# A change to a kernel

A Trainium2 kernel in raw Bass. Each change is traced through the code before it is run; then its result is given, and at the end why.

## The inputs

From the reference program:

~~~python
D_MODEL = 1024
BATCH = 1
SEQ = 512
DEPTH = 2
D_CONV = D_MODEL
CONV_WIDTH = 3
RET_HEADS = 4
RET_QK_DIM = 128
RET_V_DIM = 256
RET_QK = RET_HEADS * RET_QK_DIM
RET_V = RET_HEADS * RET_V_DIM
CHUNK = 128
ROPE_BASE = 10000.0
D_FF = 4 * D_MODEL
EPS = 1e-6
MAX_START = 1024
IN_SIZES = (D_CONV, D_CONV, D_CONV, RET_QK, RET_QK, RET_V, RET_V, D_MODEL, D_MODEL)
D_IN = 3 * D_CONV + 2 * RET_QK + 2 * RET_V + 2 * D_MODEL
DEPTH_2 = 1
MEM_LEN = 256
NSA_HEADS = 8
NSA_KV_HEADS = 2
NSA_HEAD_DIM = 64
NSA_REP = NSA_HEADS // NSA_KV_HEADS
CMP_BLOCK = 32
CMP_STRIDE = 16
SEL_BLOCK = 64
N_SELECT = 16
WINDOW = 512
Q_BLOCK = 128
NSA_WIDTH = NSA_HEADS * NSA_HEAD_DIM
KV_WIDTH = NSA_KV_HEADS * NSA_HEAD_DIM
GMLP_WIDTH = 256
GMLP_GROUPS = 4
GMLP_CHUNK = 128
CONV_WIDTH_2 = 256
CONV_TAPS = 31
MIX_WIDTH = NSA_WIDTH + GMLP_WIDTH + CONV_WIDTH_2
IN_WIDTH = sum(IN_SPLITS)
XATTN_HEADS = 4
XATTN_HEAD_DIM = D_MODEL // XATTN_HEADS
D_FF_2 = 2816
FFN_CONV_TAPS = 3
NEG_INF = -1e30
def setup_inputs(seed=0):
    out = dict(first_inputs(seed))
    for name, value in second_inputs(seed + 1).items():
        if name != "x":
            out[name + "_2"] = value
    return out
def setup_inputs(seed=0):
    import zlib
    import numpy as np
    out = dict(_drawn_inputs(seed))
    spreads = {}
    factors = {'ret_norm': 6.43,
     'mix_norm_g_2': 3.499,
     'gmlp_ln_g_2': 8.0,
     'gmlp_ln_b_2': 8.0,
     'gmlp_bs_2': 8.0,
     'conv_dw_b_2': 3.565,
     'conv_ln_g_2': 6.051,
     'conv_ln_b_2': 7.83,
     'mix_out_g_2': 3.609,
     'xattn_norm_g_2': 8.0,
     'mem_norm_g_2': 8.0,
     'ffn_norm_g_2': 4.938,
     'ffn_dw_b_2': 4.994,
     'final_norm_g_2': 2.913}
    for name, (base, spread) in spreads.items():
        noise = np.random.default_rng([zlib.crc32(name.encode()), seed]).standard_normal(out[name].shape)
        drawn = base * np.exp(spread * noise) if base else spread * noise
        out[name] = __import__('jax').numpy.asarray(drawn.astype(out[name].dtype))
    for name, factor in factors.items():
        out[name] = (out[name] * factor).astype(out[name].dtype)
    return out
~~~

## The kernel

This version passes the check below. Parts that the changes do not touch are left out, as marked.

~~~python
from contextlib import ExitStack
import numpy as np
import concourse.bass as bass
from concourse import mybir
F32 = mybir.dt.float32
F32R = mybir.dt.float32r
I32 = mybir.dt.int32
BF16 = mybir.dt.bfloat16
ALU = mybir.AluOpType
ACT = mybir.ActivationFunctionType
AX = mybir.AxisListType.X
P = 128
T = 512
D = 1024
KB = D // P
NC = T // P
LAYERS = 2
HEADS = 4
DV = 256
# ... lines 20 to 27 left out
VV, QK, CC, CU, CB, G, GA, CONV, GB, RET, WO = 0, 8, 16, 24, 32, 40, 48, 56, 64, 72, 80
UP0, UP1, DN0, UP2, DN1, UP3, DN2, DN3 = 88, 96, 104, 112, 120, 128, 136, 144
UNITS = 152
LAYER_SPLITS = 72
LAYER_SRC = 48
W_IN_COL = {QK: 3 * D, VV: 4 * D, CC: D, CU: 2 * D, CB: 0, G: 5 * D, GA: 6 * D, GB: 7 * D}
U2 = LAYERS * UNITS
NSA_HEADS, NSA_KV, HD, REP = 8, 2, 64, 4
CMP_BLOCK, CMP_STRIDE = 32, 16
N_CMP = (T - CMP_BLOCK) // CMP_STRIDE + 1
TAPS, FFN_TAPS = 31, 3
MEM = 256
XH = 4
F2 = 2816
FB = F2 // P
KV0 = NSA_HEADS * HD
GATES = 3 * NSA_HEADS
# ... lines 45 to 53 stand in the diff
OUT = MV + KB
XQ = OUT + KB
XO = XQ + KB
FFN = XO + KB
GROUPS = [(0, 8), (8, 8), (16, FB - 16)]
# ... lines 59 to 61 left out
UP_UNITS = [(UPG[n] + 2 * i + side, b0 + i, side, n, i) for n, (b0, n_b) in enumerate(GROUPS) for i in range(n_b) for side in range(2)]
LAST_F = 4
LAST_PARTS = [(DNG[2] + LAST_F + n, LAST_F + n % LAST_F, n // LAST_F) for n in range(2 * (KB - LAST_F))]
ITS = [(c, rp) for c in reversed(range(NC)) for rp in range(REP // 2)]
STEPS2 = [(it, b, c, rp) for it, (c, rp) in enumerate(ITS) for b in range(2)]
N_STEPS = len(STEPS2)
# ... lines 68 to 74 stand in the diff
TINY = 1e-30
V1_GAINS2, V1_CONV = 0, 7 * KB
V1_RET = V1_CONV + 3 * LAYERS * KB
V1_FREQ = V1_RET + LAYERS * KB
V1_GAINS = V1_FREQ + 5
V1_END = V1_GAINS + 2 * LAYERS * KB
# ... lines 81 to 86 left out
S_AT = [(0, 0), (1, 0), (2, 0), (1, S_COLS[1])]
P_AT = [sum(S_COLS[:j]) for j in range(NC)]
def layer_stack_kernel(nc, d, out):
    ctx = ExitStack()
    with ctx:
        def sb(name, shape, dt=F32):
            return ctx.enter_context(nc.sbuf_tensor(name, shape, dt))
        def sem(name):
            return ctx.enter_context(nc.semaphore(name))
        x = sb("x", [P, KB * T])
        raw = [sb(f"raw{i}", [P, KB, P]) for i in range(2)]
        wh = [sb(f"wh{i}", [P, KB, P], F32R) for i in range(4)]
        wl = [sb(f"wl{i}", [P, KB, P], F32R) for i in range(4)]
        with nc.sbuf_tensor("a_f32", [P, 2 * KB * T], F32) as a_f32:
            af = a_f32
        ah, al = sb("ah", [P, KB * T], F32R), sb("al", [P, KB * T], F32R)
# ... lines 103 to 105 left out
        with nc.sbuf_tensor("c_f32", [P, 2 * KB * T], F32) as c_f32:
            cf = c_f32
# ... lines 108 to 122 left out
        gates = sb("gates", [P, NC, GATES])
# ... lines 124 to 130 left out
        rstd = sb("rstd", [P, T])
        tmp = [sb(f"tmp{i}", [P, T]) for i in range(2)]
        tmp2 = sb("tmp2", [P, T])
        ident = sb("ident", [P, P])
# ... lines 135 to 139 left out
        rstd_tok = sb("rstd_tok", [P, NC])
# ... lines 141 to 144 left out
        inv_freq, inv_turn, turn, turn_pi, pi_under = (vectors1[:, V1_FREQ + i:V1_FREQ + i + 1] for i in range(5))
# ... lines 146 to 155 left out
        o_at = [(t[:, at:at + T], t[:, at + T:at + 2 * T]) for t, at in ((d2, 4 * T), (d2, 6 * T), (d1, 2560), (d1, 0))]
        o_sum = d1[:, 2560 + 2 * T:2560 + 3 * T]
        v_tok = cf[:, KB * T:2 * KB * T].rearrange("p (c v) -> p c v", c=NC)
        q_t = [cf[:, f * T:(f + 1) * T] for f in range(4)]
# ... lines 160 to 165 stand in the diff
        cv_a = [cf[:, (14 + i) * T:(15 + i) * T] for i in range(2)]
        cmp_w1 = [d1[:, i * 2048:(i + 1) * 2048].rearrange("p (n j) -> p n j", j=HD) for i in range(2)]
        cmp_win = [d2[:, i * 1024:i * 1024 + CMP_BLOCK * N_CMP].rearrange("p (n b) -> p n b", b=N_CMP) for i in range(2)]
# ... lines 169 to 188 left out
        aux = ctx.enter_context(nc.psum_tensor("aux", [P, 4, T], F32))
        o_banks = ctx.enter_context(nc.psum_tensor("o_banks", [P, 2, T], F32))
        o_ps = [o_banks[:, i] for i in range(2)]
        stat_ps = aux[:, 3]
        out_ps = [aux[:, 0], aux[:, 1], aux[:, 2], unit_ps[0][:]]
        EARLY, LATE = slice(P, T), slice(0, P)
        v_ps = [[o_ps[0], o_ps[1], unit_ps[0][:], unit_ps[1][:]], [aux[:, c] for c in range(NC)]]
        ang = d2[:, 3 * T:4 * T]
        def four_k(t):
            return t[:].rearrange("p a b -> p (a b)").rearrange("p (k f) -> p k f", k=4)
        def p_buf(k):
            if k >= N_STEPS - 4:
# ... lines 201 to 206 stand in the diff
        w_hi, w_lo, mm, evac = sem("w_hi"), sem("w_lo"), sem("mm"), sem("evac")
        x_in = [sem(f"x_in{i}") for i in range(4)]
        vec_in, const_in, pos_in = sem("vec_in"), sem("const_in"), sem("pos_in")
        ones_set = sem("ones_set")
        in_src, in_hi, in_lo = sem("in_src"), sem("in_hi"), sem("in_lo")
        sq_done, ssq_src, ssq_mm, std_done = sem("sq_done"), sem("ssq_src"), sem("ssq_mm"), sem("std_done")
        ang_done, trig_done = sem("ang_done"), sem("trig_done")
        dve_step = sem("dve_step")
        qk_done, v_out, tok_done, table_in = sem("qk_done"), sem("v_out"), sem("tok_done"), sem("table_in")
        tap_done, gate_done = sem("tap_done"), sem("gate_done")
        s_done, p_done, pv_done, o_out = sem("s_done"), sem("p_done"), sem("pv_done"), sem("o_out")
        v_centred = sem("v_centred")
# ... lines 219 to 226 stand in the diff
        mem_sq, mem_rms, mem_scaled, mem_tr, mem_hi, mem_lo = (sem("mem_sq"), sem("mem_rms"), sem("mem_scaled"), sem("mem_tr"),
                                                               sem("mem_hi"), sem("mem_lo"))
        s_att, s_cmp, shift_att, shift_cmp = sem("s_att"), sem("s_cmp"), sem("shift_att"), sem("shift_cmp")
        exp_att, exp_cmp, p_ready, pc_ready = sem("exp_att"), sem("exp_cmp"), sem("p_ready"), sem("pc_ready")
        t_att, pt_ready, o_att, o_taken = sem("t_att"), sem("pt_ready"), sem("o_att"), sem("o_taken")
        cv_sum, cv_mean, cv_sqs, cv_var, cv_std, cv_n, cv_y = (sem(n) for n in ("cv_sum", "cv_mean", "cv_sqs", "cv_var", "cv_std", "cv_n", "cv_y"))
        part_src, part_sqd, part_sum, part_ms, part_std = (sem(n) for n in ("part_src", "part_sqd", "part_sum", "part_ms", "part_std"))
        src2 = sem("src2")
        mean_out = sem("mean_out")
        w_att, p_act = sem("w_att"), sem("p_act")
        xs_mm, xs_shift, x_exp, xp_ready, xt_mm, xt_copy, xo_mm = (sem(n) for n in (
            "xs_mm", "xs_shift", "x_exp", "xp_ready", "xt_mm", "xt_copy", "xo_mm"))
        ffn_src, ffn_tap, ffn_pre, ffn_silu = sem("ffn_src"), sem("ffn_tap"), sem("ffn_pre"), sem("ffn_silu")
        gained, rstd_half, fin_x = sem("gained"), sem("rstd_half"), [sem(f"fin_x{i}") for i in range(2)]
        out_st = sem("out_st")
        dve_begun, pe_begun = sem("dve_begun"), sem("pe_begun")
# ... lines 243 to 252 left out
        def _(sp):
# ... lines 254 to 259 left out
            for l in range(LAYERS):
                for f in range(KB):
                    if l or f > 1:
                        sp.wait_ge(w_lo, l * UNITS + VV + f + 1)
                    k, col = l * KB + f % 4 * 2, W_IN_COL[VV] + f // 4 * T
# ... lines 265 to 306 left out
            def load2(u, src, col, n_col=P, k0=0, n_k=KB):
                sp.wait_ge(w_lo, u + 1)
                sp.dma_start(raw[u % 2][:, 0:n_k, 0:n_col], src[:, k0:k0 + n_k, col:col + n_col]).then_inc(raw_in[u % 2], 16)
            def load_units(u0, n, src, col, step=P):
                with sp.Fori(0, n // 4) as i:
                    for j in range(4):
                        u = u0 + j
                        sp.wait_ge(w_lo, i * 4 + (u + 1))
# ... lines 315 to 321 stand in the diff
                    sp.dma_start(dst, src).then_inc(c2_in, 16)
            load_units(MK, KB, v2["wk_2"], 0)
            for m in range(KB):
                u, k, col = MV + m, m % 2 * 4, m // 2 * MEM
                sp.wait_ge(w_lo, u + 1)
                sp.dma_start(four_k(raw[u % 2]), v2["wv_2"][:, k:k + 4, col:col + MEM]).then_inc(raw_in[u % 2], 16)
            for first, name in ((OUT, "w_out_2"), (XQ, "wq_2"), (XO, "wo_2")):
                load_units(first, KB, v2[name], 0)
            def load_pairs(u0, b0, n):
                with sp.Fori(0, n // 2) as i:
                    for j in range(4):
                        u = u0 + j
                        sp.wait_ge(w_lo, i * 4 + (u + 1))
                        sp.dma_start(raw[u % 2][:], v2["up_2"][:, :, bass.ds(i * (2 * P) + ((j % 2) * F2 + (b0 + j // 2) * P), P)]).then_inc(raw_in[u % 2], 16)
            def load_down(u0, b0, n):
                with sp.Fori(0, 2) as i:
                    for j in range(4):
                        u = u0 + j
                        sp.wait_ge(w_lo, i * 4 + (u + 1))
                        sp.dma_start(raw[u % 2][:, 0:n], v2["down_2"][:, b0:b0 + n, bass.ds(i * (4 * P) + j * P, P)]).then_inc(raw_in[u % 2], 16)
# ... lines 342 to 369 left out
        def _(act):
# ... lines 371 to 400 left out
            for name, tile in (("ident", ident), ("decay", decay)):
# ... lines 402 to 405 left out
            for l in range(LAYERS):
# ... lines 407 to 416 left out
                def take_v(g):
                    for h in (2 * g, 2 * g + 1):
                        for c in range(NC):
                            act.activation(v_tok[:, c, h * DV:(h + 1) * DV], v_ps[g][c][:, (h % 2) * DV:(h % 2 + 1) * DV], ACT.Copy,
                                           scale=rstd_tok[:, c:c + 1], accum_out=v_sum[:, h, c:c + 1]).then_inc(v_out, 1)
# ... lines 422 to 494 left out
            def ahead2(u):
                act.wait_ge(mm, u + 1)
                if u + 4 < U_END:
                    split_w(u + 4, u % 4)
            def loop_ahead(u0, n, body=None):
                with act.Fori(0, n // 4) as i:
                    for j in range(4):
                        u = u0 + j
                        act.wait_ge(mm, i * 4 + (u + 1))
                        slot = u % 4
                        act.wait_ge(raw_in[u % 2], i * 32 + 16 * ((u + 4) // 2 + 1))
                        act.activation(wh[slot][:], raw[u % 2][:], ACT.Copy).then_inc(w_hi, 1)
# ... lines 507 to 513 left out
            act.activation(mem_ms[:], mem_ms[:], ACT.Sqrt, scale=1.0 / D, bias=eps[:, 0:1]).then_inc(mem_rms, 1)
            def z_gate(f, func, dst, lanes=P):
                ahead2(U2 + f)
                act.wait_ge(evac, U2 + f + 3)
                act.activation(dst, tmp[f % 2][0:lanes], func).then_inc(z_act, 1)
# ... lines 519 to 556 stand in the diff
                ahead2(U2 + Z_Q + f)
            def exp_head(k, h):
                it, b, c, rp = STEPS2[k]
                nk = (c + 1) * P
                act.wait_ge(shift_att, 2 * k + h // 2 + 1)
                act.activation(p_buf(k)[:, h, 0:nk], aux[:, h, 0:nk], ACT.Exp, bias=row[:, 4 * b, h:h + 1],
                               accum_out=row[:, 4 * b + 1, h:h + 1]).then_inc(exp_att, 1)
            def take_turn(k, n):
# ... lines 565 to 567 left out
                dst, at = (tmp[it % 2], N_CMP) if n < 0 else (pt_att[KEY_TURNS.index((k, n)) % 4], P)
                act.activation(dst[0:at, :], o_ps[j % 2][0:at, :], ACT.Copy).then_inc(pt_ready, 1)
            def weigh(k):
                it, b, c, rp = STEPS2[k]
                act.wait_ge(w_att, k + 1)
# ... lines 573 to 578 stand in the diff
            act.wait_ge(mixed, 2)
            for i in range(2):
                act.activation(part_sq[i], y_gm[i], ACT.Square).then_inc(part_sqd, 1)
            def mixer_norms(k):
# ... lines 583 to 586 left out
                elif k == CV_STEP + 3:
                    act.wait_ge(cv_n, 1)
                    for i in range(2):
                        act.activation(part_sq[i], y_cv[i], ACT.Tanh).then_inc(cv_y, 1)
# ... lines 591 to 593 left out
            def mem_copy(k):
                if k < KB:
                    act.wait_ge(mm, MK + k + 1)
                    act.activation(mem_k[:, k * MEM:(k + 1) * MEM], unit_ps[0][:, (k % 2) * MEM:(k % 2 + 1) * MEM], ACT.Copy).then_inc(evac, 1)
                elif k % 2:
                    act.wait_ge(mm, MK + k + 1)
                    col = (k - KB) // 2 * MEM
# ... lines 601 to 727 left out
        def _(dve):
# ... lines 729 to 761 left out
            src = tmp[1][:]
            for n_pi in (PI_1, PI_2, PI_3):
                wait_step()
                done(dve.scalar_tensor_tensor(out=ang, in0=tmp2[:], scalar=float(-n_pi), in1=src, op0=ALU.mult, op1=ALU.add))
                src = ang
# ... lines 767 to 777 left out
            with dve.Fori(0, LAYERS) as l:
# ... lines 779 to 787 left out
                def loop(n, per, body):
                    with dve.Fori(0, n // 4) as i:
                        for j in range(4):
                            used = [0]
                            def step_done(ins):
                                used[0] += 1
                                ins.then_inc(dve_step, 1)
                            def step_wait(i=i, j=j, used=used):
                                dve.wait_ge(dve_step, l * STEPS + i * (4 * per) + (base + cnt[0] + j * per + used[0]))
                            body(i * 4 + j, j, step_done, step_wait)
                            assert used[0] == per, (used, per)
                    cnt[0] += n * per
                def unit_done(first, f):
                    dve.wait_ge(mm, u0 + first + f + 1)
                def norm_factor(n):
# ... lines 803 to 805 left out
                    dve.sem_inc(dve_begun, 1)
                dve.sem_inc(evac, KB)
                dve.wait_ge(const_in, 16 * 2)
                by_tok = tmp[0][:].rearrange("p (c t) -> p c t", c=NC)
                done_l(dve.tensor_tensor(by_tok, rstd[:].rearrange("p (c t) -> p c t", c=NC), ident[:].unsqueeze(1).broadcast_to([P, NC, P]), ALU.mult))
                wait_l()
                dve.tensor_reduce(rstd_tok[:], by_tok, AX, ALU.add).then_inc(tok_done, 1)
                dve.wait_ge(trig_done, 2)
# ... lines 814 to 827 stand in the diff
                    dve.wait_ge(qk_done, l * KB + f + 1)
                    dve.tensor_tensor(tmp[0][:], ps[:], cos_r, ALU.mult)
                    dve.tensor_tensor(tmp[1][0:64], ps[64:128], sin_r[64:128], ALU.mult)
# ... lines 831 to 837 stand in the diff
                loop(KB, 0, c_units)
                def tap(n, f):
# ... lines 840 to 853 left out
                def b_units(f, j, step_done, step_wait):
                    unit_done(CB, f)
                    dve.tensor_tensor(tmp[0][:], unit_ps[j % 2][:], rstd[:], ALU.mult).then_inc(evac, 1)
# ... lines 857 to 865 left out
                def decay_scores(h):
# ... lines 867 to 869 left out
                    for n in range(NC):
                        bank, col = S_AT[n]
# ... lines 872 to 993 left out
            IL = KB + LAYERS * LAYER_SPLITS
            SQ = LAYERS * 2 * KB
            count = {id(dve_step): step[0], id(evac): 2 + U2, id(in_lo): IL}
            last = [(dve_step, step[0])]
            def go():
                dve.wait_ge(*last[0])
            def did(ins, s=dve_step):
                count[id(s)] = count.get(id(s), 0) + 1
                ins.then_inc(s, 1)
                last[0] = (s, count[id(s)])
            def mult(dst, a, b, s=dve_step):
                go()
                did(dve.tensor_tensor(dst, a, b, ALU.mult), s)
# ... lines 1007 to 1017 left out
            def z_done(f):
                dve.wait_ge(mm, U2 + f + 1)
            def z_ps(f):
                return unit_ps[f % 2]
            def z_scaled(f, dst):
                z_done(f)
                mult(dst, z_ps(f)[:], rstd[:], evac)
            def taps():
                order = [(n, 0) for n in range(6)] + [(n + 6 * (1 - i), i) for n in range(TAPS - 6) for i in (1, 0)] + [(n, 1) for n in range(TAPS - 6, TAPS)]
                for n, i in order:
                    src, w = hp[i][:, n:n + T], conv_taps[:, n, i:i + 1]
# ... lines 1029 to 1035 left out
            def some_taps(n):
                for _ in range(n):
                    next(tap, None)
            def windows(i):
                src = cmp_in[i]
                win_src = bass.AP(src.tensor, src.offset, [src.ap[0], [1, CMP_BLOCK], [CMP_STRIDE, N_CMP]])
                go()
                did(dve.tensor_tensor(cmp_win[i], win_src, cmp_pe[i].unsqueeze(2).broadcast_to([P, CMP_BLOCK, N_CMP]), ALU.add), win_done)
            def conv_input(i):
                dve.wait_ge(z_act, i + 1)
                mult(hp[i][:, TAPS - 1:], cv_a[i], tmp[1][:])
            z_scaled(Z_A0, cv_a[0])
# ... lines 1048 to 1053 stand in the diff
            halves = conv_taps[:, TAPS + 1:TAPS + 3]
            go()
            did(dve.tensor_scalar(halves, halves, 0.5, None, ALU.mult))
# ... lines 1057 to 1075 stand in the diff
            for c in range(2):
# ... lines 1077 to 1098 stand in the diff
                did(dve.bn_stats(bn[:, c], v_ln[:, c]))
# ... lines 1100 to 1111 stand in the diff
                lanes = slice(k * MEM, (k + 1) * MEM)
                go()
                did(dve.scalar_tensor_tensor(out=meml[:, lanes], in0=aux[:, k // 2, (k % 2) * MEM:(k % 2 + 1) * MEM], scalar=gains2[:, 3, k:k + 1],
                                             in1=memh[:, lanes].bitcast(F32), op0=ALU.mult, op1=ALU.subtract), mem_lo)
            def z_query(f):
                z_done(Z_Q + f)
# ... lines 1118 to 1145 left out
            def weigh(k):
# ... lines 1147 to 1153 left out
                at = NSA_HEADS * (1 + b) + REP * rp
# ... lines 1155 to 1159 left out
            def by_query(t):
# ... lines 1161 to 1172 left out
            def compressed_weights():
# ... lines 1174 to 1184 left out
                for g in range(2):
                    part = by_head[:, g].rearrange("p (c r) -> p c r", c=NC)
                    mult(part, part, gates[:, :, g:NSA_HEADS:2])
                mult(p_cmp, p_cmp, by_head.unsqueeze(3).broadcast_to([P, 2, NC * REP, N_CMP]), pc_ready)
# ... lines 1189 to 1194 stand in the diff
            MEANS = {GM_STEP: (part_ms, 1, part_r[1]), CV_STEP: (cv_mean, 1, part_r[2]), CV_STEP + 1: (cv_var, 1, part_r[2]),
                     CV_STEP + 5: (part_ms, 2, part_r[2])}
            def read_mean(k):
                if k in MEANS:
                    ready, n, dst = MEANS[k]
                    dve.wait_ge(ready, n)
                    copy(dst, unit_ps[0][:], mean_out)
# ... lines 1202 to 1244 left out
            def take_out(it):
                c, rp = ITS[it]
                dve.wait_ge(o_att, 2 * (it + 1))
                dst = d2[:, 2 * rp * T:(2 * rp + 2) * T].rearrange("p (i t) -> p i t", i=2)[:, :, c * P:(c + 1) * P]
# ... lines 1249 to 1265 left out
            def nsa_factor(tokens, n):
                dve.wait_ge(part_std, n)
                go()
                did(dve.reciprocal(part_r[0][:, tokens], part_r[0][:, tokens]))
            for k, (it, b, c, rp) in enumerate(STEPS2):
# ... lines 1271 to 1296 left out
                    part_lo(3)
                mixer_norms(k)
                for n in FIRST_NORMS.get(k, ()):
# ... lines 1300 to 1308 stand in the diff
                part_norm(n)
                part_lo(n - 1)
            part_lo(KB - 1)
            IL += KB
            SQ += KB
            def norm_product(first, gain, il, sq_n):
# ... lines 1315 to 1318 left out
                dve.sem_inc(dve_begun, 1)
                with dve.Fori(0, KB // 4) as i:
                    for j in range(4):
                        f = i * 4 + j
                        dve.wait_ge(mm, i * 4 + (first + j + 1))
                        dve.tensor_tensor(blk(x, f), unit_ps[(first + j) % 2][:], blk(x, f), ALU.add).then_inc(evac, 1)
# ... lines 1325 to 1474 left out
        def _(pe):
            def ssq(n, dst=stat_ps, src=acc):
                pe.wait_ge(ssq_src, n)
                pe.matmul(dst, mean_d[:], src, start=True, stop=True).then_inc(ssq_mm, 1)
# ... lines 1479 to 1481 left out
            with pe.Fori(0, LAYERS) as l:
                u0 = l * UNITS
                def unit(first, f, j, x_hi, x_lo, ready=None):
                    u = u0 + first + f
                    pe.wait_ge(w_lo, u + 3)
# ... lines 1487 to 1493 left out
                    last.then_inc(mm, 1)
                def product(first, x_hi, x_lo, splits=None, n=KB):
                    units(pe, n, lambda f, j: unit(first, f, j, x_hi, x_lo, splits if j == 0 else None))
                def norm_product(n, first, x_hi, x_lo, splits):
                    unit(first, 0, 0, x_hi, x_lo, splits)
# ... lines 1499 to 1505 stand in the diff
                    steps = [(w, v, k, c) for w, v in ((wh, ah), (wh, al), (wl, ah)) for k in range(2) for c in range(NC)]
                    if f:
                        steps.sort(key=lambda step: step[3])
# ... lines 1509 to 1514 stand in the diff
                            if group == 0 and (f == 0 or c == 0):
                                pe.wait_ge(in_lo, l * LAYER_SPLITS + (k0 + k + 1))
                        elif w is wh:
                            if group == 0 and (f == 0 or c == 0):
                                pe.wait_ge(in_hi, l * LAYER_SPLITS + (k0 + k + 1))
                        elif k == 0 and c == 0:
                            pe.wait_ge(w_lo, u + 3)
                        col = (k0 + k) * T + c * P
                        last = pe.matmul(v_ps[group][c], v[:, col:col + P], two_k(w[j])[:, k], start=(k0 + k == 0 and w is wh and v is ah),
# ... lines 1524 to 1532 stand in the diff
                product(CC, ah, al, n=24)
                def scores(h):
                    if h:
                        pe.wait_ge(p_done, l * HEADS + h)
                    for n in range(NC):
                        bank, col = S_AT[n]
                        last = pe.matmul(aux[:, bank, col:col + S_COLS[n]], cf[:, (HEADS + h) * T + n * P:(HEADS + h) * T + (n + 1) * P],
                                         cf[:, h * T + n * P:(h + 1) * T], start=True, stop=True)
                    last.then_inc(s_done, 1)
                def values(h):
                    pe.wait_ge(p_done, l * HEADS + h + 1)
                    pe.wait_ge(v_centred, l * HEADS + h + 1)
                    if h:
                        pe.wait_ge(o_out, l * HEADS + h)
                    for b in range(2):
                        for n in range(NC):
                            col = h * DV + b * P
# ... lines 1550 to 1578 left out
            IL = KB + LAYERS * LAYER_SPLITS
# ... lines 1580 to 1591 left out
            def loop_units(first, n, x_hi, x_lo, n_k=KB, ready=None, order=None):
                order = order or range(n_k)
                with pe.Fori(0, n // 4) as i:
                    for j in range(4):
                        u = first + j
                        pe.wait_ge(w_lo, i * 4 + (u + 3))
                        pe.wait_ge(evac, i * 4 + (u + 1))
                        for at, k in enumerate(order):
                            if ready is not None and j == 0:
                                pe.wait_ge(in_lo, ready + at + 1)
                            for q, (w, v) in enumerate(((wh, x_hi), (wh, x_lo), (wl, x_hi))):
                                last = pe.matmul(unit_ps[u % 2][:], w[u % 4][:, k], v[:, k * T:(k + 1) * T],
                                                 start=(at == 0 and q == 0), stop=(at == n_k - 1 and q == 2))
                        last.then_inc(mm, 1)
            def norm_units(n, first, n_u, x_hi, x_lo, ready):
                for f in range(4):
                    run(first + f, x_hi, x_lo, unit_ps[(first + f) % 2][:], ready=None if f else ready)
                    if f == 0:
                        ssq(n)
# ... lines 1611 to 1636 stand in the diff
                        lanes = slice(g * HD, g * HD + HD)
                        out_g = 1 - g if i else g
                        last = pe.matmul(aux[out_g * HD:out_g * HD + HD, 2 * i + g, 0:N_CMP], cmp_w1[i][lanes, n], cmp_win[i][lanes, n],
# ... lines 1640 to 1646 stand in the diff
                pe.matmul(o_ps[0][lanes, 0:N_CMP], cmp_w2[0][lanes], cmp_hid[0][lanes], start=True, stop=True).then_inc(cmp_mm, 1)
# ... lines 1648 to 1676 stand in the diff
                first = f < KB or f % 2 == 0
                if m == 0:
                    pe.wait_ge(w_lo, u + 3)
                    if first:
                        pe.wait_ge(evac, u + 2)
                for n in range(4):
# ... lines 1683 to 1687 left out
                    else:
                        k = (0 if first else 4) + n
                        tokens = slice(k * MEM + m * P, k * MEM + (m + 1) * P)
# ... lines 1691 to 1693 left out
                if m:
                    last.then_inc(mm, 1)
            MEANS = {GM_STEP: (part_src, 1, part_acc[1], part_ms), CV_STEP: (cv_sum, 1, part_acc[2], cv_mean),
                     CV_STEP + 1: (cv_sqs, 1, part_acc[2], cv_var), CV_STEP + 5: (part_src, 2, part_acc[2], part_ms)}
            def mixer_mean(k):
                if k in MEANS:
                    ready, count, src, done = MEANS[k]
# ... lines 1701 to 1721 left out
            def turn_block(j):
# ... lines 1723 to 1728 left out
                for h in range(REP):
                    i, g = h // 2, h % 2
                    at = (2 * g + i) * P
# ... lines 1732 to 1757 left out
            def values(k):
# ... lines 1759 to 1761 left out
                for n, j in enumerate(turns_of(k)):
                    block_values(j)
                    if n == 1:
# ... lines 1765 to 1771 stand in the diff
                        g = 2 * i + half
                        last = pe.matmul(o_ps[i][half * HD:half * HD + HD, c * P:(c + 1) * P], v_ln[:, c, g * HD:(g + 1) * HD], gm_wt[:, g * P:(g + 1) * P],
# ... lines 1774 to 1776 left out
            pe.wait_ge(evac, U2 + Z_Q + 4)
# ... lines 1778 to 1781 left out
            for k in range(N_STEPS):
# ... lines 1783 to 1787 left out
                if k == 0:
                    pe.wait_ge(evac, U2 + NZ + 2)
# ... lines 1790 to 1807 left out
            def out_first(f):
                pe.wait_ge(w_lo, OUT + f + 3)
                for at in range(4):
                    out_part(f, PART_ORDER[at], at)
            def nsa_mean(tokens, ready):
                pe.wait_ge(part_src, ready)
# ... lines 1814 to 1822 stand in the diff
            nsa_mean(LATE, 4)
            out_first(2)
            pe.wait_ge(evac, MV + KB + 2)
            out_first(3)
            for at in range(4, KB):
                pe.wait_ge(in_lo, IL + at + 1)
                for f in range(2):
                    last = out_part(f, PART_ORDER[at], at)
                    if at == KB - 1:
                        last.then_inc(mm, 1)
            for f in range(2, 4):
                for at in range(4, KB):
                    last = out_part(f, PART_ORDER[at], at)
                last.then_inc(mm, 1)
# ... lines 1837 to 1913 left out
            n_k = GROUPS[2][1]
# ... lines 1915 to 1932 left out
        def _(sp):
            x_out, o = x[:].rearrange("p (k t) -> p k t", k=KB), out.rearrange("(k p) t -> p k t", p=P)
            for half, k, end in ((0, 0, 4), (0, 4, 8), (1, 0, 4), (1, 4, 6), (1, 6, 8)):
                tokens = slice(half * T // 2, (half + 1) * T // 2)
# ... lines 1937 to 1960 left out
def kernel(x, positions, norm_mix, w_in, conv_w, w_conv_out, ret_norm, w_ret_out, w_o, norm_mlp, w_up, w_down, norm_final,
# ... lines 1962 to 1967 left out
    nc = bacc.Bacc("TRN2", target_bir_lowering=False, num_devices=1)
    constants = shape_constants()
# ... lines 1970 to 1977 stand in the diff
        return rows.reshape(-1, P).T
    arrays = {
        "x": np.asarray(x).reshape(T, D).T,
        "positions": np.asarray(positions).reshape(1, T),
        "w_in": w_in, "w_conv_out": w_conv_out, "w_ret_out": w_ret_out, "w_o": w_o, "w_up": w_up, "w_down": w_down,
        "mem": np.asarray(mem_2).reshape(MEM, D),
        "w_in_2": np.asarray(w_in_2)[0][:, z_cols], "w_out_2": np.asarray(w_out_2)[0][out_rows], "wq_2": xattn_wq_2[0], "wk_2": xattn_wk_2[0], "wv_2": xattn_wv_2[0],
# ... lines 1985 to 1995 left out
        columns(conv_dw_w_2, conv_dw_b_2, conv_ln_g_2, conv_ln_b_2), columns(ffn_dw_w_2, ffn_dw_b_2), np.concatenate([pe, pe])], axis=1)
# ... lines 1997 to 2002 left out
~~~

## The check

Each version is built for the chip and then run in the instruction-level simulator with its race detector on. The run must end, and the outputs must be finite and agree with the reference within bounds. A version can fail by a data race, a semaphore race, a deadlock, NaN or inf, wrong values, a read of memory that it has not written, or a refusal by the build. The simulator fills memory that was never written with NaN and refuses most reads of bytes that still belong to an earlier tile.

## Change 1, to the kernel above

~~~diff
--- before.py
+++ after.py
@@ -45,9 +45,13 @@
 GL0 = KV0 + 6 * P
 ZG0 = GL0 + GATES
 ZC0 = ZG0 + T
-Z_A0, Z_T0, Z_A1, Z_T1, Z_GL, Z_KC, Z_VC, Z_V0, Z_V1, Z_U0, Z_U1, Z_VS, Z_VW, Z_KS, Z_KW, Z_Q = range(16)
-Z_COLS = ([ZC0, ZC0 + 2 * P, ZC0 + P, ZC0 + 3 * P, GL0, KV0, KV0 + P, ZG0 + 2 * P, ZG0 + 3 * P, ZG0, ZG0 + P]
-          + [KV0 + i * P for i in (3, 5, 2, 4)] + [i * P for i in range(4)])
+Z_A0, Z_T0, Z_A1, Z_T1, Z_KC, Z_VC, Z_V0, Z_V1, Z_U0, Z_U1, Z_KS = range(11)
+Z_TOK, TOK_K, TOK_N = 11, (3, 3, 2), 2 * P + GATES
+Z_KW = Z_TOK + len(TOK_K)
+Z_Q = Z_KW + 1
+TOK0 = KV0 + 4 * P
+Z_COLS = ([ZC0, ZC0 + 2 * P, ZC0 + P, ZC0 + 3 * P, KV0, KV0 + P, ZG0 + 2 * P, ZG0 + 3 * P, ZG0, ZG0 + P, KV0 + 2 * P]
+          + [TOK0] * len(TOK_K) + [KV0 + 3 * P] + [i * P for i in range(4)])
 NZ = len(Z_COLS)
 MK = U2 + NZ
 MV = MK + KB
@@ -68,7 +72,7 @@
 TURNS = [(k, n) for k, (it, b, c, rp) in enumerate(STEPS2) for n in [*range(c + 1)] + [-1] * b]
 KEY_TURNS = [turn for turn in TURNS if turn[1] >= 0]
 GM_STEP, CV_STEP = 4, 5
-TAPS_AT = [3, 0, 5, 6]
+TAPS_AT = [0, 0, 5, 6]
 GM_PARTS, CV_PARTS = 12, 13
 FIRST_NORMS = {8: (0, 1, 2, 3), 11: (4,), 12: (5,), 14: (6, 7)}
 PART_ORDER = [4, 5, 6, 7, 0, 1, 2, 3]
@@ -160,6 +164,7 @@
         k_att = [cf[:, (4 + b) * T:(5 + b) * T] for b in range(2)]
         p_cmp = cf[:, 6 * T:8 * T].rearrange("p (g m n) -> p g m n", g=2, n=32)[:, :, :, 0:N_CMP]
         v_att = [cf[:, (8 + b) * T:(9 + b) * T].rearrange("p (c v) -> p c v", c=NC) for b in range(2)]
+        v_both = cf[:, 8 * T:10 * T].rearrange("p (b c v) -> p b c v", b=2, c=NC)
         cmp_in = [cf[:, (10 + i) * T:(11 + i) * T] for i in range(2)]
         v_ln = cf[:, 10 * T:12 * T].rearrange("p (c v) -> p c v", c=NC)
         gm_u = [cf[:, (12 + i) * T:(13 + i) * T] for i in range(2)]
@@ -201,6 +206,8 @@
                 at = (k - N_STEPS + 4) * T
                 return af[:, at:at + T].rearrange("p (r k) -> p r k", r=REP)
             return p_att[k % 3] if k else p_first
+        def tok_k(t):
+            return t[:].rearrange("p a b -> p (a b)")[:, 0:TOK_K[0] * TOK_N].rearrange("p (k f) -> p k f", k=TOK_K[0])
         def two_k(t):
             return t[:].rearrange("p a b -> p (a b)").rearrange("p (k f) -> p k f", k=2)
         raw_in = [sem(f"raw_in{i}") for i in range(2)]
@@ -219,8 +226,8 @@
         o_sq_sum = sem("o_sq_sum")
         o_sq, var_done, o_std, y_done = sem("o_sq"), sem("var_done"), sem("o_std"), sem("y_done")
         vec2_in, c2_in, mem_in = sem("vec2_in"), sem("c2_in"), sem("mem_in")
-        win_done, att_v, z_act, gate_tok = sem("win_done"), sem("att_v"), sem("z_act"), sem("gate_tok")
-        z_tr, cmp_mm, cmp_gelu, cmp_out = sem("z_tr"), sem("cmp_mm"), sem("cmp_gelu"), sem("cmp_out")
+        win_done, att_v, z_act, gate_tok, gate_act = sem("win_done"), sem("att_v"), sem("z_act"), sem("gate_tok"), sem("gate_act")
+        cmp_mm, cmp_gelu, cmp_out = sem("cmp_mm"), sem("cmp_gelu"), sem("cmp_out")
         gm_in = sem("gm_in")
         gm_tr, gm_var, gm_std, gm_ready, ws_ready, mix_mm, mixed = (sem("gm_tr"), sem("gm_var"), sem("gm_std"), sem("gm_ready"),
                                                              sem("ws_ready"), sem("mix_mm"), sem("mixed"))
@@ -315,7 +322,13 @@
                         sp.dma_start(raw[u % 2][:], src[:, :, bass.ds(i * (4 * step) + (col + j * step), P)]).then_inc(raw_in[u % 2], 16)
             v2 = {n: d[n].rearrange("(k p) f -> p k f", p=P) for n in ("w_in_2", "w_out_2", "wq_2", "wk_2", "wv_2", "wo_2", "up_2", "down_2")}
             for f, col in enumerate(Z_COLS):
-                load2(U2 + f, v2["w_in_2"], col)
+                part = f - Z_TOK
+                if 0 <= part < len(TOK_K):
+                    u, k, n_k = U2 + f, sum(TOK_K[:part]), TOK_K[part]
+                    sp.wait_ge(w_lo, u + 1)
+                    sp.dma_start(tok_k(raw[u % 2])[:, 0:n_k], v2["w_in_2"][:, k:k + n_k, col:col + TOK_N]).then_inc(raw_in[u % 2], 16)
+                else:
+                    load2(U2 + f, v2["w_in_2"], col)
                 if f == 0:
                     sp.dma_start(mem_raw, d["mem"].rearrange("(c p) f -> p c f", p=P)).then_inc(mem_in, 16)
                 for dst, src in loads[2 * f:2 * f + 2]:
@@ -519,38 +532,36 @@
             z_gate(Z_T0, ACT.Sigmoid, tmp[1][:])
             ahead2(U2 + Z_A1)
             z_gate(Z_T1, ACT.Sigmoid, tmp[1][:])
-            z_gate(Z_GL, ACT.Sigmoid, tmp[0][0:GATES], GATES)
             ahead2(U2 + Z_KC)
-            act.wait_ge(z_tr, 1)
-            act.activation(gates[:], aux[:, 2, 0:NC * GATES].rearrange("p (c h) -> p c h", c=NC), ACT.Copy).then_inc(gate_tok, 1)
             ahead2(U2 + Z_VC)
             z_gate(Z_V0, ACT.Gelu_apprx_tanh, y_gm[0])
             z_gate(Z_V1, ACT.Gelu_apprx_tanh, y_gm[1])
+            z_gate(Z_U0, ACT.Gelu_apprx_tanh, gm_u[0])
             act.wait_ge(cmp_mm, 4)
             for i in range(2):
                 for g in range(2):
                     out_g = 1 - g if i else g
                     lanes = slice(out_g * HD, out_g * HD + HD)
                     act.activation(cmp_hid[i][lanes], aux[lanes, 2 * i + g, 0:N_CMP], ACT.Gelu_apprx_tanh).then_inc(cmp_gelu, 1)
-            z_gate(Z_U0, ACT.Gelu_apprx_tanh, gm_u[0])
+            z_gate(Z_U1, ACT.Gelu_apprx_tanh, gm_u[1])
             act.wait_ge(cmp_mm, 8)
             act.activation(k_cmp[:], o_ps[0][:, 0:N_CMP], ACT.Copy).then_inc(cmp_out, 1)
             for g in range(2):
                 act.activation(v_cmp[:, g], aux[0:N_CMP, g, 0:HD], ACT.Copy).then_inc(cmp_out, 1)
-            z_gate(Z_U1, ACT.Gelu_apprx_tanh, gm_u[1])
+            ahead2(U2 + Z_KS)
             act.wait_ge(gm_tr, 1)
             for n in range(2):
                 act.activation(v_ln[:, 2 * n:2 * n + 2], aux[:, n].rearrange("p (c v) -> p c v", c=2), ACT.Copy).then_inc(gm_in, 1)
-            ahead2(U2 + Z_VS)
-            for b, f in enumerate((Z_VW, Z_KS)):
-                ahead2(U2 + f)
-                act.wait_ge(z_tr, b + 2)
-                act.activation(v_att[b], o_ps[b].rearrange("p (c v) -> p c v", c=NC), ACT.Copy).then_inc(att_v, 1)
+            for n in range(len(TOK_K)):
+                ahead2(U2 + Z_TOK + n)
+            act.wait_ge(gate_tok, 1)
+            for c in range(NC):
+                act.activation(v_both[:, :, c], aux[:, c, 0:2 * P].rearrange("p (b v) -> p b v", b=2), ACT.Copy, scale=rstd_tok[:, c:c + 1]).then_inc(att_v, 1)
+            ahead2(U2 + Z_KW)
             for k in range(KB):
                 act.wait_ge(mem_tr, k // 2 + 1)
                 act.activation(memh[:, k * MEM:(k + 1) * MEM], aux[:, k // 2, (k % 2) * MEM:(k % 2 + 1) * MEM], ACT.Copy,
                                scale=gains2[:, 3, k:k + 1]).then_inc(mem_hi, 1)
-            ahead2(U2 + Z_KW)
             act.wait_ge(gm_var, 1)
             act.activation(mv[:, :, 1], mv[:, :, 1], ACT.Sqrt, bias=eps[:, 0:1]).then_inc(gm_std, 1)
             for f in range(3):
@@ -573,6 +584,7 @@
                 for h in range(2, REP):
                     p = p_buf(k)[:, h, 0:(c + 1) * P]
                     act.activation(p, p, ACT.Copy, scale=row[:, 4 * b + 3, h:h + 1]).then_inc(p_act, 1)
+            act.activation(gates[:], gates[:], ACT.Tanh, scale=0.5).then_inc(gate_act, 1)
             for h in range(REP):
                 exp_head(0, h)
             ahead2(U2 + Z_Q + 3)
@@ -814,14 +826,15 @@
                 done_l(dve.tensor_tensor(cos_r, cos[:], rstd[:], ALU.mult))
                 done_l(dve.tensor_tensor(sin_r, sin[:], rstd[:], ALU.mult))
                 done_l(dve.tensor_tensor(rstd2, rstd[:], rstd[:], ALU.mult))
-                for h in range(HEADS):
+                def centre(h):
                     head = v_tok[:, :, h * DV:(h + 1) * DV]
                     dve.wait_ge(v_out, l * 16 + (h + 1) * NC)
                     done_l(dve.tensor_scalar(v_sum[:, h], v_sum[:, h], -1.0 / DV, None, ALU.mult))
                     wait_l()
                     dve.tensor_tensor(head, head, v_sum[:, h].unsqueeze(2).broadcast_to([P, NC, DV]), ALU.add).then_inc(v_centred, 1)
+                centre(0)
+                centre(1)
                 wait_l()
-                dve.sem_inc(dve_begun, 1)
                 def rope(f, j, step_done, step_wait):
                     ps = unit_ps[j % 2]
                     unit_done(QK, f)
@@ -831,7 +844,10 @@
                     dve.tensor_tensor(tmp[1][64:128], ps[0:64], sin_r[0:64], ALU.mult).then_inc(evac, 1)
                     dve.wait_ge(evac, u0 + QK + f + 3)
                     dve.tensor_tensor(blk(cf, f), tmp[0][:], tmp[1][:], ALU.add).then_inc(qk_done, 1)
-                loop(KB, 0, rope)
+                for f in range(KB):
+                    rope(f, f % 4, None, None)
+                    if f < 2:
+                        centre(2 + f)
                 def c_units(f, j, step_done, step_wait):
                     unit_done(CC, f)
                     dve.tensor_tensor(blk(d1, f), unit_ps[j % 2][:], rstd2, ALU.mult).then_inc(evac, 1)
@@ -1048,6 +1064,11 @@
             for i in range(2):
                 go()
                 did(dve.memset(hp[i][:, 0:TAPS - 1], 0.0))
+            by_tok = q_t[0].rearrange("p (c t) -> p c t", c=NC)
+            go()
+            did(dve.tensor_tensor(by_tok, rstd[:].rearrange("p (c t) -> p c t", c=NC), ident[:].unsqueeze(1).broadcast_to([P, NC, P]), ALU.mult))
+            go()
+            did(dve.tensor_reduce(rstd_tok[:], by_tok, AX, ALU.add))
             z_scaled(Z_T0, tmp[1][:])
             z_scaled(Z_A1, cv_a[1])
             dve.wait_ge(vec2_in, 16)
@@ -1057,19 +1078,17 @@
             conv_input(0)
             some_taps(3)
             z_scaled(Z_T1, tmp[1][:])
-            some_taps(3)
-            z_done(Z_GL)
-            mult(tmp[0][0:GATES], z_ps(Z_GL)[0:GATES], rstd[0:GATES], evac)
+            some_taps(2)
             conv_input(1)
             some_taps(2)
             z_scaled(Z_KC, cmp_in[0])
             dve.wait_ge(std_done, LAYERS * 2 + 2)
             windows(0)
-            some_taps(2)
+            some_taps(3)
             z_scaled(Z_VC, cmp_in[1])
             windows(1)
-            some_taps(2)
-            z_scaled(Z_V0, tmp[1][:])
+            some_taps(3)
+            z_scaled(Z_V0, tmp[0][:])
             dve.wait_ge(mem_rms, 1)
             go()
             did(dve.reciprocal(mem_ms[:], mem_ms[:]))
@@ -1077,22 +1096,22 @@
                 go()
                 did(dve.tensor_scalar(mem_raw[:, c], mem_raw[:, c], mem_ms[:, c:c + 1], None, ALU.mult), mem_scaled)
             some_taps(2)
-            dve.wait_ge(gate_tok, 1)
-            z_scaled(Z_V1, tmp[0][:])
+            z_scaled(Z_V1, tmp[1][:])
             some_taps(5)
+            dve.wait_ge(z_act, 3)
+            z_scaled(Z_U0, tmp[0][:])
             dve.wait_ge(c2_in, C2_LOADS * 16)
             ws = gm_wt.rearrange("p (g t) -> p g t", g=4)
             mult(ws, ws, tril[:].unsqueeze(1).broadcast_to([P, 4, P]), ws_ready)
-            some_taps(3)
+            some_taps(4)
             dve.wait_ge(z_act, 4)
-            z_scaled(Z_U0, tmp[1][:])
+            z_scaled(Z_U1, tmp[1][:])
             some_taps(4)
-            dve.wait_ge(z_act, 5)
-            z_scaled(Z_U1, tmp[0][:])
-            some_taps(4)
-            dve.wait_ge(z_act, 6)
-            z_scaled(Z_VS, tmp[1][:])
-            some_taps(1)
+            z_scaled(Z_KS, k_att[0])
+            go()
+            dve.sem_inc(evac, len(TOK_K))
+            count[id(evac)] += len(TOK_K)
+            some_taps(2)
             dve.wait_ge(gm_in, 2)
             for c in range(NC):
                 go()
@@ -1100,12 +1119,10 @@
             for c in range(NC):
                 go()
                 did(dve.bn_aggr(mv[:, c], bn[:, c]), gm_var if c == NC - 1 else dve_step)
-            some_taps(1)
-            dve.wait_ge(z_act, 7)
-            z_scaled(Z_VW, tmp[0][:])
+            some_taps(9)
+            z_done(Z_KW - 1)
+            mult(gates[:], aux[:, :, 2 * P:TOK_N], rstd_tok[:].unsqueeze(2).broadcast_to([P, NC, GATES]), gate_tok)
             some_taps(4)
-            z_scaled(Z_KS, k_att[0])
-            some_taps(5)
             z_scaled(Z_KW, k_att[1])
             for k in range(KB):
                 dve.wait_ge(mem_hi, k // 2 * 2 + 2)
@@ -1189,6 +1206,9 @@
             shift(0, 0)
             shift(0, 1)
             z_query(3)
+            dve.wait_ge(gate_act, 1)
+            go()
+            did(dve.tensor_scalar(gates[:], gates[:], 0.5, 0.5, ALU.mult, ALU.add))
             def sum_of(dst, a, b, s):
                 go()
                 did(dve.tensor_tensor(dst, a, b, ALU.add), s)
@@ -1300,9 +1320,9 @@
                     first_norm(n)
                 if k == N_STEPS - 1:
                     nsa_sums(EARLY, 2)
-                    nsa_factor(EARLY, 3)
             take_out(len(ITS) - 1)
             nsa_sums(LATE, 6)
+            nsa_factor(EARLY, 3)
             nsa_factor(LATE, 4)
             part_norm(4)
             for n in range(5, KB):
@@ -1499,7 +1519,7 @@
                     ssq(n)
                     for f in range(1, KB):
                         unit(first, f, f % 4, x_hi, x_lo)
-                def v_unit(f):
+                def v_unit(f, inside=None):
                     u, j, group = u0 + VV + f, f % 4, f // 4
                     pe.wait_ge(w_hi, u + 1)
                     k0 = f % 4 * 2
@@ -1509,6 +1529,8 @@
                     for at, (w, v, k, c) in enumerate(steps):
                         if f == 0 and at == 2:
                             pe.wait_ge(evac, u0 + 2)
+                        if inside is not None and at == 6:
+                            inside()
                         if f == 4 and (w, v, k, c) == (wh, ah, 0, NC - 1):
                             pe.wait_ge(std_done, l * 2 + 1)
                         if v is al:
@@ -1524,9 +1546,7 @@
                                          stop=(k0 + k == KB - 1 and w is wl))
                     last.then_inc(mm, 1)
                 for f in range(KB):
-                    v_unit(f)
-                    if f == 2:
-                        ssq(l * 2 + 1)
+                    v_unit(f, (lambda: ssq(l * 2 + 1)) if f == 3 else None)
                 pe.wait_ge(v_out, l * 16 + 8)
                 pe.sem_inc(pe_begun, 1)
                 product(QK, ah, al)
@@ -1611,26 +1631,15 @@
                 loop_units(first + 4, n_u - 4, x_hi, x_lo)
             def z(f, ready=None):
                 run(U2 + f, ah, al, unit_ps[f % 2][:], ready=ready)
-            def turn(dst, src):
-                for c in range(NC):
-                    last = pe.transpose(dst[:, c * P:(c + 1) * P], src[:, c * P:(c + 1) * P], ident[:])
-                return last
             def both_sums():
                 ssq(LAYERS * 2 + 1, aux[:, 2], acc2)
                 ssq(LAYERS * 2 + 1)
             z(0, IL - KB)
             run(U2 + 1, ah, al, unit_ps[1][:], inside=both_sums)
-            for f in range(2, Z_KC + 1):
-                z(f)
-            pe.wait_ge(z_act, 3)
-            for c in range(NC):
-                last = pe.transpose(aux[:, 2, c * GATES:(c + 1) * GATES], tmp[0][0:GATES, c * P:(c + 1) * P], ident[0:GATES, 0:GATES])
-            last.then_inc(z_tr, 1)
-            for f in range(Z_VC, Z_V1 + 1):
+            for f in range(2, Z_U0 + 1):
                 z(f)
             pe.wait_ge(c2_in, C2_LOADS * 16)
             pe.wait_ge(win_done, 2)
-            pe.wait_ge(gate_tok, 1)
             for n in range(CMP_BLOCK):
                 for i in range(2):
                     for g in range(2):
@@ -1640,7 +1649,7 @@
                                          start=(n == 0), stop=(n == CMP_BLOCK - 1))
                         if n == CMP_BLOCK - 1:
                             last.then_inc(cmp_mm, 1)
-            z(Z_U0)
+            z(Z_U1)
             pe.wait_ge(cmp_gelu, 4)
             for g in range(2):
                 lanes = slice(g * HD, g * HD + HD)
@@ -1648,29 +1657,38 @@
             for g in range(2):
                 lanes = slice((1 - g) * HD, (1 - g) * HD + HD)
                 pe.matmul(aux[0:N_CMP, g, 0:HD], cmp_hid[1][lanes], cmp_w2[1][lanes], start=True, stop=True).then_inc(cmp_mm, 1)
-            z(Z_U1)
-            pe.wait_ge(z_act, 5)
+            z(Z_KS)
+            pe.wait_ge(z_act, 4)
             pe.wait_ge(cmp_out, 3)
             for c in range(NC):
                 for i in range(2):
                     last = pe.transpose(aux[:, c // 2, (c % 2) * DV + i * P:(c % 2) * DV + (i + 1) * P], y_gm[i][:, c * P:(c + 1) * P], ident[:])
             last.then_inc(gm_tr, 1)
-            z(Z_VS)
-            z(Z_VW)
-            pe.wait_ge(evac, U2 + Z_VS + 3)
-            turn(o_ps[0], tmp[1][:]).then_inc(z_tr, 1)
-            z(Z_KS)
-            pe.wait_ge(evac, U2 + Z_VW + 3)
-            turn(o_ps[1], tmp[0][:]).then_inc(z_tr, 1)
+            def tok_unit(n):
+                u, k0 = U2 + Z_TOK + n, sum(TOK_K[:n])
+                pe.wait_ge(w_lo, u + 3)
+                for c in (2, 3, 0, 1):
+                    if n == 0 and c == 0:
+                        pe.wait_ge(gm_in, 2)
+                    for k in range(TOK_K[n]):
+                        tokens = slice((k0 + k) * T + c * P, (k0 + k) * T + (c + 1) * P)
+                        for q, (v, w) in enumerate(((ah, wh), (al, wh), (ah, wl))):
+                            last = pe.matmul(aux[:, c, 0:TOK_N], v[:, tokens], tok_k(w[u % 4])[:, k],
+                                             start=(k0 + k + q == 0), stop=(k0 + k == KB - 1 and q == 2))
+                last.then_inc(mm, 1)
+            for n in range(len(TOK_K)):
+                tok_unit(n)
+            z(Z_KW)
+            pe.wait_ge(att_v, NC)
+            pe.wait_ge(gate_tok, 1)
             pe.wait_ge(mem_scaled, 2)
-            pe.wait_ge(gm_in, 2)
             for k in range(KB):
                 for c in range(2):
                     col = (k % 2) * MEM + c * P
                     last = pe.transpose(aux[:, k // 2, col:col + P], mem_raw[:, c, k * P:(k + 1) * P], ident[:])
                 if k % 2:
                     last.then_inc(mem_tr, 1)
-            for f in range(Z_KW, Z_Q + 3):
+            for f in range(Z_Q, Z_Q + 3):
                 z(f)
             def mem_half(f, m):
                 u = MK + f
@@ -1765,7 +1783,6 @@
                         turns(k, 4)
             pe.wait_ge(gm_ready, 1)
             pe.wait_ge(ws_ready, 1)
-            pe.wait_ge(att_v, 2)
             for i in range(2):
                 for c in range(NC):
                     for half in range(2):
@@ -1814,9 +1831,9 @@
                 pe.matmul(aux[:, 3, tokens], mean_n[:], part_acc[0][:, tokens], start=True, stop=True).then_inc(part_ms, 1)
             turns(N_STEPS - 1, 0)
             pe.wait_ge(exp_att, REP * N_STEPS)
-            nsa_mean(EARLY, 3)
             pe.wait_ge(in_lo, IL + 4)
             out_first(0)
+            nsa_mean(EARLY, 3)
             values(N_STEPS - 1)
             out_first(1)
             pe.wait_ge(part_std, 3)
@@ -1970,8 +1987,9 @@
     freq = constants.pop("inv_freq")
     by_query = np.arange(NSA_HEADS * HD).reshape(NSA_KV, REP, HD).transpose(1, 0, 2).reshape(-1)
     by_gate = np.arange(GATES).reshape(NSA_KV, REP, 3).transpose(2, 1, 0).reshape(-1)
+    keys_first = np.arange(6 * P).reshape(6, P)[[0, 1, 2, 4, 3, 5]].reshape(-1)
     z_cols, out_rows = np.arange(np.shape(w_in_2)[-1]), np.arange(D)
-    z_cols[0:KV0], z_cols[GL0:GL0 + GATES] = by_query, GL0 + by_gate
+    z_cols[0:KV0], z_cols[KV0:GL0], z_cols[GL0:GL0 + GATES] = by_query, KV0 + keys_first, GL0 + by_gate
     out_rows[0:KV0] = by_query
     def columns(*vectors):
         rows = np.concatenate([np.asarray(v).reshape(-1, np.shape(v)[-1]) for v in vectors])
~~~

### Trace

1. Hunks in order.
- Constants: units renumbered. A0..KS are 0..10, three token units 11..13, KW 14, Q 15..18; NZ = 11+3+1+4 = 19.
- `TAPS_AT[0]` 3→0.
- New views: `v_both` on cf 8T..10T, and `tok_k` on raw/wh/wl.
- Semaphores: `gate_act` added, `z_tr` dropped.
- SP: token loads into `raw[u % 2]`.
- ACT: z sequence reordered, gates through Tanh, `v_both` copies scaled by `rstd_tok`.
- DVE layer loop: `centre(2)`, `centre(3)` go inside an unrolled rope; one `dve_begun` increment removed.
- DVE z part: `rstd_tok` rebuilt, new tmp slots, `sem_inc(evac, 3)`, gates from `aux`, a 0.5/0.5 affine.
- DVE end: `nsa_factor(EARLY, 3)` later.
- PE: `ssq` inside `v_unit(3)`, `tok_unit`, waits moved, `nsa_mean(EARLY, 3)` later.
- Host: columns permuted by `keys_first`.

2. Columns. `keys_first` is [0,1,2,4,3,5], so position 3 holds old block 4 (KW), 4 holds old 3 (VS) and 5 holds VW; the gates follow at GL0. `TOK0 = KV0 + 4 * P` with width 2·128+24 = 280 covers VS, VW, gates. Z_COLS index 10 is KV0+2P (KS) and index 14 is KV0+3P (KW). Every name meets its old data.

3. Token loads. `tok_k` takes 3·280 = 840 of 1024 floats; parts are 3, 3, 2 k-blocks, summing to 8. Does the split read unwritten bytes in the tail? Both raw buffers were filled whole by earlier units, as `load2` with its defaults fills all 1024, so the tail is old finite data, and `tok_unit` never reads it. Each part is one DMA of 16, so `raw_in` keeps its count.

4. `tok_unit` accumulation. For n = 0, k = 0, q = 0 `start` is set in each of banks 0..3; `stop` comes at k0+k = 7, q = 2, in n = 2. Between the three token units PE issues nothing else, and each c has its own bank, so no other `start` clears the bits; the Trainium skill's PSUM page clears per bank. The output is 280 fp32, inside 512. `ah[:, tokens]` is stationary, 128 by 128; the weights stream. The product is token-major, as gates and v need.

5. Who last used those banks? Banks 2 and 3 held the compressed hidden sums; PE waited `cmp_gelu` 4. Banks 0 and 1 held the `v_cmp` outputs (`cmp_out` 3) and then the gm transposes; `if n == 0 and c == 0: pe.wait_ge(gm_in, 2)` stands before either is written, since the order is 2, 3, 0, 1. The compressed matmuls lost their `gate_tok` wait: could they overwrite a statistic in bank 2 or 3? They wait `win_done` 2, and `windows(0)` comes after DVE's `std_done >= LAYERS*2+2`. Ordered.

6. Readers of the token banks. DVE waits `z_done(Z_KW - 1)`, mm ≥ U2+14, the third token unit. It reads columns 256..279 of all four banks and raises `gate_tok`. ACT waits `gate_tok` 1 and then copies bank by bank, so the two engines never share a bank. The memory transposes wait `att_v` 4 and `gate_tok` 1. Meanwhile `z(Z_KW)` uses `unit_ps[0]`. No bank conflict.

7. evac counts. After unit f evac is U2+f+3. KS gives U2+13; `sem_inc(evac, 3)` after `go()` gives U2+16. `z` of KW (u = U2+14) needs KS gone from `unit_ps[0]`, and its wait at u+1 = U2+15, the form in `loop_units`, is met only after the increment. Q0 goes to bank 1, last used by U1. KW then takes evac to U2+17, which Q1 (bank 0) needs. `count[id(evac)] += 3` keeps later `go()` targets right, and `U2 + NZ + 2` is unchanged.

8. tmp slots and z_act. ACT uses `tmp[f % 2]`: T0, T1 → 1, V0 (6) → 0, V1 (7) → 1, U0 (8) → 0, U1 (9) → 1; DVE writes the same. U0 waits z_act 3 (V0), U1 waits z_act 4 (V1). V1 over T1's bytes follows `conv_input(1)`, which waited z_act 2. PE waits z_act 4 before transposing `y_gm`, now T0, T1, V0, V1. z_act ends at 6; no printed wait asks for more.

9. DVE no longer waits for U0 or U1's Gelu explicitly. Is its later read of `gm_u` loose? ACT issues the `v_ln` copies after the U1 Gelu, and DVE waits `gm_in` 2. The Trainium skill calls ScalarE's queue strict FIFO. That orders it, provided the detector counts ACT completion as in order; a small residue.

10. Cycle among the engines? PE runs units 0..8, then the compressed matmuls. ACT's `z_gate(Z_U0)` needs mm of 8 and DVE's U0, which needs z_act 3: done earlier. ACT then does the Gelus, which PE needs after U1. `z_gate(Z_U1)` needs U1, which precedes PE's `cmp_gelu` wait. ACT's `ahead2(U2 + Z_KS)` needs KS, which PE runs before the gm transposes. `gm_in` releases the token units, then gates, `att_v`, transposes. `ahead2` is called once per unit in order. c2_in is waited after unit 8, as before. No cycle.

11. `rstd_tok` and gates. DVE rewrites `rstd_tok` after `z_scaled(Z_A0)`, through scratch `q_t[0]` = cf 0..T; mm for A0 shows PE finished with the MLP operands, and the query lands there later. The views of lines 146–155 are left out. ACT reads `rstd_tok` after `gate_tok`. ACT's Tanh of 0.5x also follows that wait; DVE waits `gate_act` 1 and applies 0.5·t + 0.5, the sigmoid. Tanh sits before `exp_head(0, h)` and depends on nothing later. `v_both[:, :, c]` matches `v_att[b][:, c]`. PE's removed `att_v` 2 is covered by 4 earlier.

12. Taps. Order begins with six taps of i = 0; 3+2 = 5 run before `conv_input(1)`, legal. Printed calls total 41 before and 43 after; with `TAPS_AT` 55 becomes 54. All 62 need the unprinted calls, which supply the rest; whether one fewer matters cannot be seen.

13. Layer loop. In `v_unit(3)` steps are sorted by c; six per c, so `at == 6` is the start of c = 1. `ssq` writes `aux[:, 3]`, while group 0 sits in `o_ps` and `unit_ps`. For f = 4 the c = 3 step waits `std_done`. `centre(2)` follows rope 0 and `centre(3)` rope 1; rope writes cf 0..8T, `v_tok` is 8T..16T. Could scores overwrite `aux` before ACT's second `take_v`? QK evacuations from f = 2 on follow `centre(3)`, which waited v_out 16, and scores need QK. `loop(KB, 0, rope)` had added 0 steps, so dve_step totals hold. No printed line waits on `dve_begun`.

14. End. PE waits in_lo IL+4, runs `out_first(0)`, then the EARLY mean into bank 3 after all exps. DVE's EARLY sums precede `take_out`, which needs the values after that mean; the reciprocal moved later feeds nothing PE needs before. `part_std` 3 still guards the LATE mean. No cycle.

15. Weighing. No printed line fails. The riskiest new access is token units over banks that held other work, closed by `cmp_gelu` 4, `cmp_out` 3 and `gm_in` 2. What remains is the hidden tap tally, any unprinted wait on `dve_begun` or z_act, and the FIFO reliance for `gm_u`. The forecast is a pass.

Verdict before the run: it passes the check (chance of passing: 77 in 100).

### Result

The version passed the check. It also gave the right result on a Trainium2 chip.

## Why change 1 passed

A near version failed with a data race:

~~~text
PsumBankConflict: PSUM bank conflict (core 0): Activation READ(aux) and the earlier DVE READ(aux) both use PSUM bank 2, partitions 0-31, and nothing orders them: the earlier instruction is DVE instruction #893 and engine Activation is only synchronized with DVE instructions through #868.
Prior Instruction I-8835 : DVE TensorTensor wait:S[dve_step]>=208 out=[dt.float32@gates_set:[[96, 128], [1, 96]]] in=[dt.float32@aux_set+256:[[2048, 128], [512, 4], [1, 24]], dt.float32@rstd_tok_set:[[4, 128], [1, 4], [0, 24]]] op=AluOpType.mult  update:S[gate_tok]++1
[cut]
~~~

From that version to this one:

~~~diff
--- before.py
+++ after.py
@@ -555,5 +555,5 @@
             for n in range(len(TOK_K)):
                 ahead2(U2 + Z_TOK + n)
-            act.wait_ge(tok_done, LAYERS + 1)
+            act.wait_ge(gate_tok, 1)
             for c in range(NC):
                 act.activation(v_both[:, :, c], aux[:, c, 0:2 * P].rearrange("p (b v) -> p b v", b=2), ACT.Copy, scale=rstd_tok[:, c:c + 1]).then_inc(att_v, 1)
@@ -585,5 +585,4 @@
                     p = p_buf(k)[:, h, 0:(c + 1) * P]
                     act.activation(p, p, ACT.Copy, scale=row[:, 4 * b + 3, h:h + 1]).then_inc(p_act, 1)
-            act.wait_ge(gate_tok, 1)
             act.activation(gates[:], gates[:], ACT.Tanh, scale=0.5).then_inc(gate_act, 1)
             for h in range(REP):
@@ -1070,5 +1069,5 @@
             did(dve.tensor_tensor(by_tok, rstd[:].rearrange("p (c t) -> p c t", c=NC), ident[:].unsqueeze(1).broadcast_to([P, NC, P]), ALU.mult))
             go()
-            did(dve.tensor_reduce(rstd_tok[:], by_tok, AX, ALU.add), tok_done)
+            did(dve.tensor_reduce(rstd_tok[:], by_tok, AX, ALU.add))
             z_scaled(Z_T0, tmp[1][:])
             z_scaled(Z_A1, cv_a[1])
~~~

The easiest place to break is the shared read of the token product. `aux` banks 0 to 3 hold 280 columns each: DVE's `mult(gates[:], aux[:, :, 2 * P:TOK_N], ...)` reads columns 256 to 279 of all four, and ACT's `v_both` copies read columns 0 to 255 of one bank at a time. The bytes are disjoint, but the bank decides. The Trainium skill's PSUM page reports that a ScalarE read with a VectorE read on one bank and quadrant collides even at disjoint columns.

This version orders them by `act.wait_ge(gate_tok, 1)` before the copies, because the gate product itself increments `gate_tok`. The near version waited there on `tok_done` at `LAYERS + 1`, raised by the `tensor_reduce` that makes `rstd_tok`. That protects the scale operand only; its `gate_tok` wait stood later, before the Tanh, so it protected `gates` and not the banks.

The message names the pair: the DVE read is instruction #893, which updates `gate_tok`; Activation is synchronized with DVE only through #868, and both read bank 2, partitions 0-31. On a chip the near version was not run; a collision there is likely if the two reads overlap in time.

The later memory transposes into the same banks wait for both readers: `att_v` at `NC` and `gate_tok` at 1.

The trace in hindsight. The forecast was right. Step 6 decided it: `gate_tok` is raised by DVE's read of all four banks and awaited before ACT's copies, the very order whose absence failed the near version. Step 12 rested on left-out lines for the remaining taps, step 7 took the `evac` wait inside `run` from the form of `loop_units`, and step 13 could see only printed waits for `dve_begun`. Step 9 left ACT's completion order as a doubt. The pass settles these for the simulator: no race was reported on `gm_u`, no wait on `dve_begun` hung, and the outputs stayed within bounds. The chip run gave a right result.

To carry over. When two engines begin to read different columns of the same PSUM banks, check that one waits on a semaphore that shows the other's read itself complete, such as one that this read raises. A wait on the producer of a shared scale operand does not order the two reads.
